# A change to a kernel

A Trainium2 kernel in raw Bass. Each change is traced through the code before it is run; then its result is given, and at the end why.

## The inputs

From the reference program:

~~~python
D_MODEL = 1024
BATCH = 1
SEQ = 256
DEPTH = 2
DEC_BATCH = 8
DEC_SEQ = 4
PAST_LEN = 256
PAGE_SIZE = 128
HEAD_DIM = 64
N_HEADS_A = 8
N_KV_A = 2
N_IDX_HEADS = 4
D_IDX = 64
IDX_TOPK_MAX = 256
N_HEADS_B = 8
N_KV_B = 2
MOBA_BLOCK = 256
MOBA_TOPK_MAX = 3
N_GROUPS = 4
EXPERTS_PER_GROUP = 8
N_EXPERTS = N_GROUPS * EXPERTS_PER_GROUP
D_EXPERT = 256
TOPK_IN_GROUP = 2
MOE_ROW_BLOCK = 128
ROPE_THETA = 10000.0
RMS_EPS = 1e-6
Q_BLOCK_DSA = 128
Q_BLOCK_MOBA = 32
WIDTH_A = N_HEADS_A * HEAD_DIM
KV_WIDTH_A = N_KV_A * HEAD_DIM
WIDTH_B = N_HEADS_B * HEAD_DIM
KV_WIDTH_B = N_KV_B * HEAD_DIM
IN_SPLITS = (WIDTH_A, KV_WIDTH_A, KV_WIDTH_A, N_IDX_HEADS * D_IDX, D_IDX, N_IDX_HEADS,
             WIDTH_B, KV_WIDTH_B, KV_WIDTH_B, D_MODEL, D_MODEL)
D_IN = sum(IN_SPLITS)
kernel_name = 'dsa_moba_hier_moe_decoder_step'
~~~

The reference program's inputs, by name, type and shape:

~~~text
x_prompt: float32 [1, 256, 1024]
x_sample: float32 [8, 4, 1024]
c_prompt: float32 [1, 1024]
c_sample: float32 [8, 1024]
cache_k_a: float32 [2, 20, 128, 2, 64]
cache_v_a: float32 [2, 20, 128, 2, 64]
cache_idx_k: float32 [2, 20, 128, 64]
cache_k_b: float32 [2, 20, 128, 2, 64]
cache_v_b: float32 [2, 20, 128, 2, 64]
page_table: int32 [8, 2]
w_ada: float32 [2, 1024, 6144]
b_ada: float32 [2, 6144]
g_mix: float32 [2, 1024]
w_in: float32 [2, 1024, 3908]
w_proj_a: float32 [2, 512, 1024]
w_proj_b: float32 [2, 512, 1024]
w_out: float32 [2, 1024, 1024]
g_ffn: float32 [2, 1024]
w_router_group: float32 [2, 1024, 4]
b_router_group: float32 [2, 4]
w_router_expert: float32 [2, 1024, 32]
b_router_expert: float32 [2, 32]
w_exp_gate: float32 [2, 32, 1024, 256]
w_exp_up: float32 [2, 32, 1024, 256]
w_exp_down: float32 [2, 32, 256, 1024]
g_final: float32 [1024]
~~~

## The kernel

This version passes the check below. Parts that the changes do not touch are left out, as marked.

~~~python
from contextlib import ExitStack
import concourse.bass as bass
import numpy as np
from concourse import mybir
F32 = mybir.dt.float32
I32 = mybir.dt.int32
ALU = mybir.AluOpType
ACT = mybir.ActivationFunctionType
AX = mybir.AxisListType.X
D = 1024
DEPTH = 2
NP, NB, TS = 256, 8, 4
NS = NB * TS
T = NP + NS
# ... lines 15 to 19 left out
N_EXP, D_EXP, N_GRP = 32, 256, 4
# ... lines 21 to 24 left out
KD = D // 128
# ... lines 26 to 28 left out
PAIR = 2048
RING = 12
PAIRS = 144
# ... lines 32 to 35 left out
P_PROJ, P_OUT, P_EXP = 40, 44, 48
TB = T // 3
SLOTS = 2 * T
BLK = 32
MAXBLK = T // BLK
SLOTP = SLOTS + BLK
SB = [(i * 128, min(128, SLOTS - i * 128)) for i in range((SLOTS + 127) // 128)]
C_ID, C_ROT, C_ONE, C_LOW, C_SUM, C_ROW = (i * 128 for i in range(6))
# ... lines 44 to 50 left out
C_END = C_REV + T
# ... lines 52 to 57 left out
CHUNKS = ["qi0", "qi1", "ki", "ka", "kb"] + [f"qa{i}" for i in range(4)] + [f"qb{i}" for i in range(4)]
UNITS = [("b", 0, 0), ("b", 0, 1), ("b", 1, 0), ("b", 1, 1), ("b", 2, 0),
         ("a", 0, 0), ("a", 0, 1), ("a", 1, 0), ("a", 1, 1), ("a", 2, 0)]
# ... lines 61 to 70 stand in the diff
            "wrow", "L0.0", "L0.1", "L1.0", "L1.1", "Ls", "v0", "v1", "vt", "score"]
    for i, c in enumerate(CHUNKS[5:]):
        jobs += [f"p.{c}"] + (["v2"] if i == 0 else [])
    for i in range(len(UNITS) + 1):
# ... lines 75 to 83 left out
        if i:
            jobs += [f"o{i - 1}"]
    for m in range(KD):
# ... lines 87 to 98 stand in the diff
NBANK = 4
def stream(l):
    dense = [(l, pair) for pair in range(P_QI, P_EXP)]
    if l == 0:
        dense = [(l, P_MOD0 + k) for k in range(KD)] + dense
# ... lines 104 to 119 stand in the diff
    def __init__(self, full, drained, psum):
        self.full, self.drained, self.psum = full, drained, psum
        self.place = {job: (i % NBANK, i // NBANK) for i, job in enumerate(PLAN)}
    def ap(self, l, name):
        return self.psum[self.place[l, name][0]][:, :]
# ... lines 125 to 127 left out
    def wait_full(self, eng, l, name):
        b, i = self.place[l, name]
        eng.wait_ge(self.full[b], i + 1)
    def wait_drained(self, eng, l, name):
        b, i = self.place[l, name]
        eng.wait_ge(self.drained[b], i + 2)
    def filled(self, ins, l, name):
        ins.then_inc(self.full[self.place[l, name][0]], 1)
    def done(self, ins, l, name):
        ins.then_inc(self.drained[self.place[l, name][0]], 1)
class Signal:
    def __init__(self, sem, per, ahead=0):
        self.sem, self.ahead, self.n, self.l = sem, ahead, 0, 0
        self.per = per if isinstance(per, tuple) else (per,) * DEPTH
    def begin(self, l):
        assert l == 0 or self.n == self.per[l - 1], (self.sem.name, self.n)
        self.l, self.n = l, 0
    def up(self, ins):
        self.n += 1
        assert self.n <= self.per[self.l], (self.sem.name, self.n)
        ins.then_inc(self.sem, 1)
    def wait(self, eng, l, n=None):
        n = self.per[l] if n is None else n
        eng.wait_ge(self.sem, sum(self.per[:l]) + n + self.ahead)
    def wait_so_far(self, eng, l):
        assert l == self.l
        self.wait(eng, l, self.n)
def begin(l, *signals):
    for signal in signals:
        signal.begin(l)
def bc(ap, shape):
    return ap.to_broadcast(shape)
def decoder_trunk(nc, wstream, small, consts, pages, page_table, x_in, c_in, gfin,
                  y_out, ka_out, kb_out, ki_out, vp_out, vs_out):
    with ExitStack() as ctx:
        def sb(name, shape, dt=F32):
            return ctx.enter_context(nc.sbuf_tensor(name, shape, dt))
        def sem(name):
            return ctx.enter_context(nc.semaphore(name))
# ... lines 167 to 173 left out
        cs = sb("cs", [128, C_END])
# ... lines 175 to 186 left out
        table = sb("table", [1, 2, N_EXP + 1], I32)
        ptab = sb("ptab", [1, NB * PAGES], I32)
        dest = sb("dest", [128, 16, 3])
        cnt = sb("cnt", [128, 4, N_EXP])
        mraw = sb("mraw", [128, 512])
        yb = sb("yb", [128, 256])
        within_slots = sb("within_slots", [128, MAXBLK])
        fold = sb("fold", [128, 32])
# ... lines 195 to 197 left out
        def carve(at, *shape):
            n = int(np.prod(shape))
            a = work[:, at:at + n]
            if len(shape) == 2:
                return a.rearrange("p (a b) -> p a b", b=shape[1])
            if len(shape) == 3:
                return a.rearrange("p (a b c) -> p a b c", b=shape[1], c=shape[2])
            return a
        q = {c: carve(i * T, T) for i, c in enumerate(["qi0", "qi1"] + CHUNKS[5:])}
        q.update(ki=ki[:, :], ka=ka[:, :], kb=kb[:, :])
# ... lines 208 to 212 left out
        probsN = carve(19008, 256)
        bias_a = [carve(19264, 128), carve(0, 256), carve(256, T)]
        idx = [carve(7488, 128), carve(7616, 256), carve(7872, T)]
# ... lines 216 to 245 stand in the diff
        cleared = sem("cleared")
        extra_w = [sem(f"extra_w{i}") for i in range(EXTRA)]
# ... lines 248 to 253 left out
        rows_out = sem("rows_out")
        y_stored = sem("y_stored")
        zeroed = sem("zeroed")
        slots_made = sem("slots_made")
# ... lines 258 to 264 stand in the diff
        hits, comb_ready, combined = sem("hits"), sem("comb_ready"), sem("combined")
# ... lines 266 to 268 left out
        mods = Signal(sem("mods"), (3, 1))
        sq = Signal(sem("sq"), 2 * KD, KD)
        ss = Signal(sem("ss"), 2, 1)
        mean = Signal(sem("mean"), 2)
        root = Signal(sem("root"), 2)
        sq_added = Signal(sem("sq_added"), KD - 2)
        norm1 = Signal(sem("norm1"), (4 + KD // 2, 4 + KD))
        norm2 = Signal(sem("norm2"), 1)
        shift = Signal(sem("shift"), 2)
        shift_kept = Signal(sem("shift_kept"), 1)
        shifted = Signal(sem("shifted"), 2)
        logits = Signal(sem("logits"), 1)
        spread_rms = Signal(sem("spread_rms"), 1)
        rms_kept = Signal(sem("rms_kept"), 1)
        scaled = Signal(sem("scaled"), 2 + KD)
        counted = Signal(sem("counted"), 1)
        next_done = Signal(sem("next_done"), (1, 0))
        next_kept = Signal(sem("next_kept"), (1, 0))
        normed = Signal(sem("normed"), (KD // 2 + KD, KD + KD))
        xgain = Signal(sem("xgain"), 2 * KD)
        cosed = Signal(sem("cosed"), len(CHUNKS), 1)
        roped = Signal(sem("roped"), len(CHUNKS), 1)
        turned_in = Signal(sem("turned_in"), len(CHUNKS))
        padded = Signal(sem("padded"), 12)
        ix = Signal(sem("ix"), IX)
        soft = Signal(sem("soft"), sum(SOFT))
        exps = Signal(sem("exps"), sum(EXPS))
        merged = Signal(sem("merged"), 8)
        xmix = Signal(sem("xmix"), 8)
        route = Signal(sem("route"), ROUTE)
        rexp = Signal(sem("rexp"), 2)
        padded_x = Signal(sem("padded_x"), 1)
        xmoe = Signal(sem("xmoe"), 1)
# ... lines 302 to 308 stand in the diff
        ident = cs[:, C_ID:C_ID + 128]
        ones = cs[:, C_ONE:C_ONE + 128]
        cos, sin = cs[:, C_COS:C_COS + T], cs[:, C_SIN:C_SIN + T]
        cbias = [cs[:, C_CB0:C_CB0 + 128], cs[:, C_CB1:C_CB1 + 256], cs[:, C_SM:C_SM + T]]
        def hold(eng, count):
            eng.reg_alu(count, count, 0, ALU.max)
        def diag(t, rows0, rows, at=0, width=16):
# ... lines 316 to 322 left out
        def _(sp):
            sp.dma_start(sc[:, :, :], c_in).then_inc(cond_in, 16)
            sp.dma_start(x[:, :, :], x_in).then_inc(start_in, 16)
            sp.dma_start(cs[:, :], consts).then_inc(start_in, 16)
            def load_pages(of, w0, n, s):
                for b in range(NB):
                    for p in range(PAGES):
                        page = sp.value_load(ptab[0:1, b * PAGES + p:b * PAGES + p + 1], min_val=0, max_val=POOL - 1)
# ... lines 331 to 336 stand in the diff
            for i, (l, pair) in enumerate(STREAM):
# ... lines 338 to 345 stand in the diff
                    load_pages(pages1_at[i], 0, 3, pages1_in)
                if i in pages2_at:
                    banks.wait_full(sp, pages2_at[i], "o4")
                    load_pages(pages2_at[i], 3, 2, pages2_in)
                if i >= RING:
                    sp.wait_ge(w_free, i - RING + 1)
                sp.dma_start(ring[:, i % RING, :], wstream[l * PAIRS + pair]).then_inc(w_in[i % RING], 16)
        @block.gpsimd
        def _(g):
            nc.gpsimd.memset(qpad_i[:, :, :], 0.0).then_inc(zeroed, 1)
            nc.gpsimd.memset(qpad[:, :, :], 0.0).then_inc(zeroed, 1)
            nc.gpsimd.memset(yb[:, :], 0.0).then_inc(zeroed, 1)
# ... lines 358 to 361 left out
            for i in range(1, 4):
                part = within_slots[i * BLK:(i + 1) * BLK, :]
                nc.gpsimd.tensor_scalar(part, part, -1.0 * i * BLK, None, ALU.add).then_inc(slots_made, 1)
                g.wait_ge(slots_made, i + 1)
            g.sem_inc(cosed.sem, 1)
            g.wait_ge(zeroed, 4)
            def step(signal, ins):
                signal.up(ins)
                signal.wait_so_far(g, l)
            seen = g.alloc_register("pool_blocks")
            g.reg_mov(seen, 0)
            for l in range(DEPTH):
                g.dma_start(sm[:, l, :], small[l]).then_inc(small_in, 16)
# ... lines 375 to 381 stand in the diff
                        roped.wait(g, l, i - 1)
                    else:
                        roped.wait(g, l, 0)
                    step(cosed, nc.gpsimd.tensor_tensor(ropecos[i % 2], q[c], cos, ALU.mult))
                    if c == "kb":
                        for n in range(NIDX):
                            k, p0 = n // 2, (n % 2) * HD
                            roped.wait(g, l, 2)
# ... lines 390 to 392 left out
                for br in "ba":
                    roped.wait(g, l)
# ... lines 395 to 397 left out
                    for j in range(GQ):
                        step(padded, nc.gpsimd.tensor_copy(
                            diag(qpad, 0, 128, j * TS, TS),
                            q[f"q{br}{j}"][:, NP:T].rearrange("p (c b t) -> p c b t", b=2, t=TS)))
                for m in range(1, KD - 1):
# ... lines 403 to 409 stand in the diff
                hs = by_seq(h[:, :, NP:T], KD)
# ... lines 411 to 420 stand in the diff
                    nblk = g.value_load(table[0:1, 1, bass.ds(e, 1)], min_val=1, max_val=MAXBLK)
# ... lines 422 to 430 stand in the diff
            mm = nc.tensor.matmul
            for b in range(NBANK):
                pe.sem_inc(banks.drained[b], 1)
            pe.sem_inc(gu_done, 1)
            pe.sem_inc(hdn_ready, 1)
            pe.wait_ge(start_in, 16 * 2)
            seen = pe.alloc_register("pe_blocks")
# ... lines 438 to 443 stand in the diff
                pe.wait_ge(sq.sem, k + 1)
# ... lines 445 to 450 left out
            for l in range(DEPTH):
                begin(l, ss, shift, logits, spread_rms, counted, next_done)
                def weights(pair, of=l):
                    i = AT[of, pair]
                    pe.wait_ge(w_in[i % RING], 16 * (i // RING + 1))
                    return ring[:, i % RING, :]
                def job(name):
                    assert PLAN[len(issued)] == (l, name), (PLAN[len(issued)], name)
                    issued.append(name)
                    banks.wait_free(pe, l, name)
                    return banks.ap(l, name)
# ... lines 462 to 473 left out
                def filled(ins, name):
                    banks.filled(ins, l, name)
                    free_used()
# ... lines 477 to 505 left out
                def turn_modulation(raw, name):
                    ps = job(name)
                    if raw == "next":
                        next_kept.wait(pe, l)
                    else:
                        banks.wait_drained(pe, l, raw)
                    for j in range(4):
                        last = nc.tensor.transpose(ps[:, j * 128:(j + 1) * 128], mraw[:, j * 128:(j + 1) * 128], ident)
                    filled(last, name)
# ... lines 515 to 726 left out
                def route_logits(k):
                    xgain.wait(pe, l, 2 * (k + 1))
                    for tb in range(3):
                        last = mm(py[0:TB, tb * 36:(tb + 1) * 36], h[:, k, tb * TB:(tb + 1) * TB],
                                  sm[:, l, S_WR + k * 36:S_WR + (k + 1) * 36], start=(k == 0 and tb == 0), stop=(k == KD - 1),
                                  skip_group_check=True)
# ... lines 733 to 745 left out
                for tb in range(3):
                    mm(pgut[0:TB, tb:tb + 1], sq_sum[:, tb * TB:(tb + 1) * TB], ones[:, 0:1], start=(tb == 0), stop=False,
                       skip_group_check=True)
                sq.wait(pe, l, KD)
                for tb in range(3):
                    last = mm(pgut[0:TB, tb:tb + 1], sqt[1][:, tb * TB:(tb + 1) * TB], ones[:, 0:1], start=False, stop=True,
                              skip_group_check=True)
# ... lines 753 to 770 left out
                route.wait(pe, l, R_HOT)
# ... lines 772 to 781 left out
                for i, n in enumerate(TURNS):
                    if i % 3 == 0:
                        normed.wait(pe, l, normed.per[l] - KD + 4 * (i // 3 + 1))
# ... lines 785 to 812 stand in the diff
                        banks.wait_drained(pe, l, f"bc{i}")
# ... lines 814 to 817 left out
                def expert_weight(e, i, rounds=0):
                    j = 3 * e + i
                    if j in APART:
                        pe.wait_ge(extra_w[APART.index(j)], 16 * (l + 1))
                        return extra[APART.index(j)]
                    at = AT[l, P_EXP + j]
                    pe.wait_ge(w_in[at % RING], rounds * 16 + 16 * (at // RING + 1))
                    return ring[:, at % RING, :]
                def combine(n, last_one=False):
                    pe.wait_ge(y_kept, n + 1)
# ... lines 828 to 836 left out
                def down(n, e, rounds=0):
                    w = expert_weight(e, 2, rounds)
                    pe.wait_ge(hdn_ready, n + 1)
                    for f in range(2):
                        for c in range(4):
                            last = mm(py[32 * c:32 * c + 32, 0:256], hdn[:, f, :], w[:, f * D + c * 256:f * D + (c + 1) * 256],
                                      start=(f == 0), stop=(f == 1), skip_group_check=True)
# ... lines 844 to 869 stand in the diff
                        clear()
# ... lines 871 to 876 stand in the diff
                    if held:
                        if e:
                            pe.wait_ge(y_done, pe.snap(seen, min_val=1, max_val=200))
# ... lines 880 to 895 stand in the diff
                pe.sem_inc(w_free, 1)
# ... lines 897 to 903 stand in the diff
                    mm(pgu[:, 0:NP], ones, squared[:, m, 0:NP], start=(m == 0), stop=(m == KD - 1))
# ... lines 905 to 910 left out
        def _(a):
# ... lines 912 to 916 left out
            act(sc[:, :, :], sc[:, :, :], ACT.Silu).then_inc(silu_c, 1)
# ... lines 918 to 920 left out
            seen = a.alloc_register("act_blocks")
            a.reg_mov(seen, 0)
            for l in range(DEPTH):
                def copy_out(name, out, src):
                    banks.wait_full(a, l, name)
                    banks.done(act(out, src, ACT.Copy), l, name)
# ... lines 927 to 947 left out
                def raw(c):
# ... lines 949 to 954 left out
                    for p0 in range(0, 128, HD):
                        act(swapped[i % 3][p0:p0 + 32, :], ps[p0 + 32:p0 + 64, 0:T], ACT.Copy, scale=-1.0)
                        ins = act(swapped[i % 3][p0 + 32:p0 + 64, :], ps[p0:p0 + 32, 0:T], ACT.Copy)
# ... lines 958 to 983 left out
                for i in range(len(UNITS) + 1):
# ... lines 985 to 1012 left out
                    if i == 6:
# ... lines 1014 to 1017 left out
                        for out, src in ((ka_out[l], ka[:, :]), (kb_out[l], kb[:, :]), (ki_out[l], ki[0:HD, :]),
                                         (vp_out[l].rearrange("n p c -> p n c"), v[:, 0:2, :]), (vs_out[l], v[0:NS, 2, :])):
                            a.dma_start(out, src).then_inc(rows_out, 16)
                shift.wait(a, l, 1)
                shift_kept.up(act(shw, py[0:NCOND, 112:148], ACT.Copy))
                for k in range(KD):
                    xmix.wait(a, l, k + 1)
                    if k > 1:
                        sq_added.wait(a, l, max(1, k - 2))
# ... lines 1027 to 1030 left out
                for k in range(KD):
                    scaled.wait(a, l, 2 + k + 1)
# ... lines 1033 to 1035 left out
                route.wait(a, l, 5)
                ex = rt[2][0:TB, 0:12]
                rexp.up(act(ex, rt[1][0:TB, 0:12], ACT.Exp))
                route.wait(a, l, R_GAP)
                rexp.up(act(dest[0:TB, 6, :], dest[0:TB, 5, :], ACT.Exp))
# ... lines 1041 to 1050 stand in the diff
                    with a.Fori(0, nblk) as b:
# ... lines 1052 to 1059 stand in the diff
                act(gu[:, 0:256], pzs[:, 0:256], ACT.Copy).then_inc(zs_kept, 1)
                for k in range(KD):
                    zp.wait(a, l, k + 1)
# ... lines 1063 to 1069 stand in the diff
                a.wait_ge(final, 2 + k + 4)
                a.dma_start(y_out[:, k:k + 4, :], h[:, k:k + 4, :]).then_inc(y_stored, 16)
            a.wait_ge(y_stored, 16 * 2)
            a.wait_ge(rows_out, DEPTH * 16 * 5)
        @block.vector
        def _(d):
            V = nc.vector
            d.sem_inc(roped.sem, 1)
            d.sem_inc(y_kept, 1)
            d.sem_inc(comb_ready, 1)
            d.wait_ge(start_in, 16 * 2)
            d.wait_ge(extra_in, 16 * 2)
            V.tensor_reduce(fold[:, :], ident.rearrange("p (c s) -> p s c", c=4), AX, ALU.add).then_inc(fold_made, 1)
            V.tensor_copy(seqs[:, :].rearrange("p (b t) -> p b t", t=TS),
                          bc(ident[0:NCOND, 1:NCOND].unsqueeze(2), [NCOND, NB, TS])).then_inc(seqs_made, 1)
# ... lines 1085 to 1091 stand in the diff
                    ss.wait(d, l, 0)
                    mean.up(V.tensor_scalar(rms[:, :], pgu[:, 0:T], 1.0 / D, EPS, ALU.mult, ALU.add))
# ... lines 1094 to 1107 left out
                def gain(which, of, g0, s0):
                    mods.up(V.scalar_tensor_tensor(gsc[:, which, :, :], mod[:, s0:s0 + KD, :], 1.0,
                                                   bc(sm[:, of, g0:g0 + KD].unsqueeze(2), [128, KD, NCOND]), ALU.add, ALU.mult))
                    mods.wait_so_far(d, l)
# ... lines 1112 to 1137 left out
                def step(ins):
                    ix.up(ins)
                    ix.wait_so_far(d, l)
# ... lines 1141 to 1252 left out
                def r(ins):
                    route.up(ins)
                    route.wait_so_far(d, l)
# ... lines 1256 to 1276 left out
                shifted.wait(d, l)
# ... lines 1278 to 1284 left out
                route.wait_so_far(d, l)
# ... lines 1286 to 1293 left out
                ps = banks.ap(l, "rank")
# ... lines 1295 to 1300 stand in the diff
                banks.wait_drained(d, l, "rank")
                for i, oh in ((9, hot1), (10, hot2)):
                    r(V.tensor_tensor(tmp32, oh, d32, ALU.mult))
# ... lines 1304 to 1327 stand in the diff
                r(V.scalar_tensor_tensor(trio(3), trio(6), 1.0, trio(3), ALU.add, ALU.mult))
# ... lines 1329 to 1334 stand in the diff
                d.wait_ge(slots_made, 4)
# ... lines 1336 to 1349 stand in the diff
                    add_bias(0, l + 1, "next_t")
# ... lines 1351 to 1356 stand in the diff
                    with d.Fori(0, nblk) as b:
                        n = d.snap(seen, min_val=0, max_val=200)
                        at = d.snap(e * MAXBLK + b, min_val=0, max_val=N_EXP * MAXBLK - 1)
                        d.wait_ge(comb_ready, n + 1)
                        for i in range(2):
# ... lines 1362 to 1368 stand in the diff
                        d.wait_ge(y_done, n + 1)
                        V.tensor_copy(yb[:, :], py[:, 0:256]).then_inc(y_kept, 1)
# ... lines 1371 to 1373 left out
                for m in range(KD):
                    zp.up(V.scalar_tensor_tensor(x[:, m, 0:NP], banks.psum[m // 2][:, (m % 2) * NP:(m % 2 + 1) * NP],
                                                 mod[:, GT2 + m, 0:1], x[:, m, 0:NP], ALU.mult, ALU.add))
# ... lines 1377 to 1383 stand in the diff
                xs_new = x[:, :, NP:T].rearrange("p (c i) s -> p c i s", i=2)
                xmoe.up(V.tensor_tensor(xs_new, xs_new, mraw[:, 0:256].rearrange("p (i c s) -> p c i s", i=2, c=4), ALU.add))
                if l + 1 < DEPTH:
                    begin(l + 1, norm1)
                    xmoe.wait_so_far(d, l)
                    norm1.up(V.tensor_tensor(hs, by_seq(x[:, :, NP:T], KD), bc(gsc[:, 0, :, 1:NCOND].unsqueeze(3), hs_shape), ALU.mult))
            ss.wait(d, DEPTH, 0)
# ... lines 1391 to 1425 left out
def kernel(x_prompt, x_sample, c_prompt, c_sample, cache_k_a, cache_v_a, cache_idx_k, cache_k_b, cache_v_b,
# ... lines 1427 to 1439 left out
    at = np.cumsum([0, 512, 128, 128, 256, 64, 4, 512, 128, 128, 1024, 1024])
# ... lines 1441 to 1487 left out
    ins = {"wstream": ws, "small": sm, "consts": constants(), "pages": pages,
# ... lines 1489 to 1500 left out
    def rows(a):
# ... lines 1502 to 1512 left out
~~~

## The check

Each version is built for the chip and then run in the instruction-level simulator with its race detector on. The run must end, and the outputs must be finite and agree with the reference within bounds. A version can fail by a data race, a semaphore race, a deadlock, NaN or inf, wrong values, a read of memory that it has not written, or a refusal by the build. The simulator fills memory that was never written with NaN and refuses most reads of bytes that still belong to an earlier tile. The race detector takes semaphore waits and drains, with what follows from them, as order. Queue order serves between TensorE's matmuls and transposes, except in the row-tile case below; on another engine it does not order a compute instruction's write after an earlier compute instruction's read, whatever the distance. It also counts as data races, when nothing orders them, two engines on one PSUM bank and 32-partition quadrant, reads included; two matmuls from different row tiles of one tiling mode into one bank and quadrant; and two Pool instructions in which different Q7 cores both read or both write the same 16 partitions, the cores being counted from each operand's start partition. A wait on an engine's compute instruction covers its earlier compute instructions. Most reads of SBUF or PSUM bytes last written under another tensor's name are refused, padding included.

## Change 1, to the kernel above

~~~diff
--- before.py
+++ after.py
@@ -61,10 +61,7 @@
 def turned(u):
     return 1 if UNITS[u][1] == 0 else 2
 BETWEEN = [[f"g{n}"] for n in range(16)] + [["mod1"], ["mt1"], ["mod2"], [], ["mt2"], []]
-GATHERS = [(k, hf) for hf in range(2) for k in range(KD)]
 TURNS = (0, 2, 4, 1, 3, 5)
-ROWS_AT = 4
-NEXT_AT = 10
 NEXT_EARLY = 3
 def plan(l):
     jobs = (["mod0", "mt0"] if l == 0 else []) + ["p.qi0", "p.qi1", "p.ki", "wt", "p.ka", "wi", "p.kb",
@@ -87,12 +84,8 @@
         jobs += [f"ya{m}", f"yb{m}"]
     jobs += [f"out{m}" for m in range(KD)]
     jobs += ["rank"] + [f"h{n}" for n in TURNS]
-    for i, (k, hf) in enumerate(GATHERS):
-        if i == ROWS_AT:
-            jobs += ["rows"]
-        if i == NEXT_AT and l + 1 < DEPTH:
-            jobs += ["next_t"]
-        jobs += [f"x{k}.{hf}"]
+    if l + 1 < DEPTH:
+        jobs += ["next_t"]
     jobs += [f"bc{i}" for i in range(4)]
     return jobs
 PLAN = [(l, name) for l in range(DEPTH) for name in plan(l)]
@@ -104,16 +97,16 @@
     if l + 1 < DEPTH:
         dense += [(l + 1, P_MOD0 + k) for k in range(KD)]
     return dense + [(l, P_EXP + j) for j in range(3 * N_EXP) if j not in APART]
-EXTRA = 4
+EXTRA = 6
 APART = range(RING, RING + EXTRA)
-EARLY, ROUND = 6, RING // 3
+EARLY, ROUND = 7, RING // 3
 LATE = EARLY + (N_EXP - EARLY) // ROUND * ROUND
 STREAM = [entry for l in range(DEPTH) for entry in stream(l)]
 AT = {entry: i for i, entry in enumerate(STREAM)}
 SOFT = [5 if u[1] == 2 else 7 for u in UNITS]
 EXPS = [2 if u[1] == 2 else 4 for u in UNITS]
 IX = 68
-R_HOT, R_GAP, R_SEL0, R_SEL, R_WTS, ROUTE = 23, 24, 38, 45, 60, 64
+R_HOT, R_GAP, R_COUNTS, R_SEL0, R_WTS, R_SEL, ROUTE = 23, 24, 27, 38, 42, 49, 53
 def soft_end(u):
     return sum(SOFT[:u + 1])
 class Banks:
@@ -216,30 +209,31 @@
         picked = carve(8160, T)
         lgb = mraw[0:TB, 0:108]
         shw = mraw[0:NCOND, 128:164]
-        sqt = [carve(608 + i * T, T) for i in range(2)]
-        sq_sum = carve(1216, T)
+        sqt = [carve(7488 + i * T, T) for i in range(2)]
+        sq_sum = carve(8064, T)
         ropecos = [carve(8448 + i * T, T) for i in range(2)]
         swapped = [carve(17984 + i * T, T) for i in range(3)]
         wparts = carve(9024, T)
         vparts = carve(9312, 256)
-        xsort = carve(0, KD, SLOTP)
-        squared = carve(0, KD, T)
+        squared = carve(6304, KD, T)
         drow = carve(4864, 4, T)
         slot = carve(4864 + 4 * T, N_EXP * MAXBLK)
         rt = [carve(4864 + i * 128, 128) for i in range(10)]
         hrow = carve(6304, 3, D)
-        xs = carve(6304, KD, BLK)
-        sg = carve(6560, 2, BLK)
-        hdn = carve(6624, 2, BLK)
-        gu = carve(6688, 512)
-        sel = carve(9376, 3, SLOTS)
-        extra = [carve(11200 + i * PAIR, PAIR) for i in range(EXTRA)]
+        xs = carve(2048, KD, BLK)
+        gu = carve(2304, 512)
+        xrow = v[:, 0, :]
+        sg, hdn = (v[:, 1, i * 2 * BLK:(i + 1) * 2 * BLK].rearrange("p (i s) -> p i s", i=2) for i in range(2))
+        sel = carve(9376, 3, SLOTP)
+        sel_block = v[0:TB, 1, 4 * BLK:7 * BLK].rearrange("p (t s) -> p t s", t=3)
+        extra = [carve(at, PAIR) for at in (11200, 13248, 15296, 17344, 0, 2816)]
         hflat = h[:, :, :].rearrange("p k t -> p (k t)")
-        rows4 = hflat[:, 0:4 * T].rearrange("p (i t) -> p i t", t=T)
         hit = [hflat[:, (4 + i) * T:(5 + i) * T] for i in range(2)]
         comb = hflat[:, 6 * T:7 * T]
         P = [ctx.enter_context(nc.psum_tensor(f"ps{i}", [128, 512], F32)) for i in range(8)]
         pgu, pgut, py, pzs = P[4:]
+        px = pgut
+        pgt = py[:, 256:256 + 4 * BLK]
         banks = Banks([sem(f"full{b}") for b in range(NBANK)], [sem(f"drained{b}") for b in range(NBANK)], P[:NBANK])
         w_in = [sem(f"w_in{s}") for s in range(RING)]
         w_free = sem("w_free")
@@ -258,7 +252,8 @@
         fold_made = sem("fold_made")
         seqs_made = sem("seqs_made")
         silu_c = sem("silu_c")
-        x_staged = sem("x_staged")
+        rows_taken, rows_kept, rows_turned, x_staged = sem("rows_taken"), sem("rows_kept"), sem("rows_turned"), sem("x_staged")
+        sel_staged = sem("sel_staged")
         gu_done, gu_kept, gut_done = sem("gu_done"), sem("gu_kept"), sem("gut_done")
         silu_done, hdn_ready = sem("silu_done"), sem("hdn_ready")
         y_done, y_kept = sem("y_done"), sem("y_kept")
@@ -302,7 +297,7 @@
         sqs = Signal(sem("sqs"), 1)
         xtmp = Signal(sem("xtmp"), 10)
         zp = Signal(sem("zp"), 8)
-        xtmp4 = Signal(sem("xtmp4"), 3)
+        tabled = Signal(sem("tabled"), 13)
         block = ctx.enter_context(nc.Block())
         def within(at):
             return nc.s_assert_within(at, 0, SLOTS, skip_runtime_bounds_check_because="blocks start inside the expert's slots")
@@ -331,6 +326,9 @@
                         src = pages[bass.ds(page + of * POOL, 1), :, w0 * 128:(w0 + n) * 128]
                         sp.dma_start(pg[:, b, 0:n, p * PAGE:(p + 1) * PAGE],
                                      src.rearrange("o p (n k) -> p (o n) k", n=n)).then_inc(s, 16)
+            def load_extra(of, j):
+                sp.dma_start(extra[j], wstream[of * PAIRS + P_EXP + APART[j]]).then_inc(extra_w[j], 16)
+            last_out = {AT[l, P_OUT + 3]: l for l in range(DEPTH)}
             first_projection = {AT[l, P_PROJ]: l for l in range(DEPTH)}
             pages1_at = {RING: 0, AT[1, P_QI] + RING: 1}
             pages2_at = {AT[l, P_GATE + 5] + RING: l for l in range(DEPTH)}
@@ -338,8 +336,12 @@
                 if i - RING in first_projection:
                     of = first_projection[i - RING]
                     banks.wait_drained(sp, of, f"o{len(UNITS) - 1}")
-                    for j in range(EXTRA):
-                        sp.dma_start(extra[j], wstream[of * PAIRS + P_EXP + APART[j]]).then_inc(extra_w[j], 16)
+                    for j in range(EXTRA - 1):
+                        load_extra(of, j)
+                if i - RING in last_out:
+                    of = last_out[i - RING]
+                    banks.wait_full(sp, of, f"out{KD - 1}")
+                    load_extra(of, EXTRA - 1)
                 if i in pages1_at:
                     if i == RING:
                         sp.wait_ge(extra_in, 16 * 2)
@@ -375,7 +377,7 @@
             g.wait_ge(start_in, 16 * 2)
             g.wait_ge(extra_in, 16 * 2)
             for l in range(DEPTH):
-                begin(l, sq_added, cosed, padded, padded_x, scaled)
+                begin(l, sq_added, cosed, padded, padded_x, scaled, tabled)
                 for i, c in enumerate(CHUNKS):
                     banks.wait_drained(g, l, f"p.{c}")
                     if i >= 2:
@@ -403,7 +405,7 @@
                     sq.wait(g, l, m + 1)
                     step(sq_added, nc.gpsimd.tensor_tensor(sq_sum, sqt[0] if m == 1 else sq_sum, sqt[m % 2], ALU.add))
                 xmix.wait(g, l)
-                step(padded_x, nc.gpsimd.memset(xsort[:, :, SLOTS:SLOTP], 0.0))
+                step(padded_x, nc.gpsimd.memset(sel[:, :, SLOTS:SLOTP], 0.0))
                 logits.wait(g, l)
                 rms_kept.wait(g, l)
                 step(scaled, nc.gpsimd.tensor_tensor(h[:, :, NP:T], h[:, :, NP:T], bc(rms[:, NP:T].unsqueeze(1), [128, KD, NS]), ALU.mult))
@@ -411,10 +413,18 @@
                 step(scaled, nc.gpsimd.tensor_tensor(hs, hs, bc(mod[:, SH2:SH2 + KD, 1:NCOND].unsqueeze(3), [128, KD, NB, TS]), ALU.add))
                 for k in range(KD):
                     scaled.up(nc.gpsimd.tensor_tensor(h[:, k, 0:NP], h[:, k, 0:NP], rms[:, 0:NP], ALU.mult))
-                route.wait(g, l)
-                for k in range(KD):
-                    for hf in range(2):
-                        banks.wait_drained(g, l, f"x{k}.{hf}")
+                route.wait(g, l, R_COUNTS)
+                step(tabled, nc.gpsimd.tensor_copy(table[:, 0, 0:N_EXP], cnt[0:1, 1, :]))
+                more = yb[0:1, :].rearrange("p (n e) -> p n e", e=N_EXP)
+                for n in range(1, MAXBLK):
+                    tabled.up(nc.gpsimd.tensor_scalar(more[:, n - 1], cnt[0:1, 0, :], n * BLK + 0.5, None, ALU.is_ge))
+                tabled.wait_so_far(g, l)
+                for n in (4, 2):
+                    step(tabled, nc.gpsimd.tensor_tensor(more[:, 0:n], more[:, 0:n], more[:, n:2 * n], ALU.add))
+                step(tabled, nc.gpsimd.tensor_tensor(more[:, 0], more[:, 0], more[:, 1], ALU.add))
+                step(tabled, nc.gpsimd.tensor_scalar(table[:, 1, 0:N_EXP], more[:, 0], 1.0, None, ALU.add))
+                route.wait(g, l, R_SEL)
+                g.wait_ge(rows_out, (l + 1) * (16 * 5))
                 hold(g, seen)
                 with g.Fori(0, N_EXP) as e:
                     first = g.value_load(table[0:1, 0, bass.ds(e, 1)], min_val=0, max_val=SLOTS)
@@ -422,9 +432,9 @@
                     with g.Fori(0, nblk) as b:
                         n = g.snap(seen, min_val=0, max_val=200)
                         at = within(first + b * BLK)
-                        g.wait_ge(gu_done, n + 1)
-                        nc.gpsimd.tensor_copy(xs[:, :, :], xsort[:, :, bass.ds(at, BLK)]).then_inc(x_staged, 1)
-                        g.wait_ge(x_staged, n + 1)
+                        g.wait_ge(rows_taken, n + l + 1)
+                        nc.gpsimd.tensor_copy(sel_block, sel[0:TB, :, bass.ds(at, BLK)]).then_inc(sel_staged, 1)
+                        g.wait_ge(sel_staged, n + 1)
                         g.reg_add(seen, seen, 1)
         @block.tensor
         def _(pe):
@@ -438,6 +448,7 @@
             pe.reg_mov(seen, 0)
             blocks = pe.alloc_register("pe_expert_blocks")
             blocks_ahead = pe.alloc_register("pe_expert_blocks_ahead")
+            pe.sem_inc(rows_taken, 1)
             def add_square(k):
                 return mm(pgu[:, 0:T], ones, h[:, k, :], start=(k == 0), stop=(k == KD - 1))
             for k in range(KD):
@@ -785,28 +796,34 @@
                     turn_h(n)
                 if l + 1 < DEPTH:
                     next_modulation(range(NEXT_EARLY, KD))
-                for i, (k, hf) in enumerate(GATHERS):
-                    if i == ROWS_AT:
-                        ps = job("rows")
-                        route.wait(pe, l, R_WTS)
-                        for tb in range(3):
-                            last = nc.tensor.transpose(ps[0:4, tb * TB:(tb + 1) * TB], dest[0:TB, 7:11, tb], ident[0:TB, 0:TB])
-                        filled(last, "rows")
-                    if i == NEXT_AT and l + 1 < DEPTH:
-                        turn_modulation("next", "next_t")
-                    ps = job(f"x{k}.{hf}")
-                    if k == 0:
-                        route.wait(pe, l, (R_SEL0, R_SEL)[hf])
-                        banks.wait_drained(pe, l, "h5")
+                def take_rows(picks):
                     for tb in range(3):
-                        last = mm(ps[:, 0:T], hrow[0:TB, tb, k * 128:(k + 1) * 128], sel[0:TB, tb, hf * T:(hf + 1) * T],
-                                  start=(tb == 0), stop=(tb == 2))
-                    filled(last, f"x{k}.{hf}")
+                        for c in range(4):
+                            last = mm(px[32 * c:32 * c + 32, 0:256], picks[:, tb, :],
+                                      hrow[0:TB, tb, c * 256:(c + 1) * 256], start=(tb == 0), stop=(tb == 2), skip_group_check=True)
+                    last.then_inc(rows_taken, 1)
+                def turn_rows():
+                    for i in range(2):
+                        last = nc.tensor.transpose(px[:, 256 + i * 128:256 + (i + 1) * 128], xrow[:, i * 128:(i + 1) * 128], ident)
+                    last.then_inc(rows_turned, 1)
+                route.wait(pe, l, R_SEL0)
+                padded_x.wait(pe, l)
+                for n in TURNS:
+                    banks.wait_drained(pe, l, f"h{n}")
+                take_rows(sel[0:TB, :, 0:BLK])
+                hold(pe, seen)
+                pe.wait_ge(rows_kept, pe.snap(seen, min_val=0, max_val=200) + l + 1)
+                turn_rows()
+                if l + 1 < DEPTH:
+                    turn_modulation("next", "next_t")
                 for i in range(4):
                     ps = job(f"bc{i}")
                     if i == 0:
-                        route.wait(pe, l)
-                    filled(mm(ps[:, 0:T], cs[0:4, C_ONE:C_ONE + 128], rows4[0:4, i, :], start=True, stop=True), f"bc{i}")
+                        route.wait(pe, l, R_WTS)
+                    for tb in range(3):
+                        last = mm(ps[:, tb * TB:(tb + 1) * TB], bc(dest[0:TB, 7 + i, tb:tb + 1], [TB, 128]), ident[0:TB, 0:TB],
+                                  start=True, stop=True)
+                    filled(last, f"bc{i}")
                 zbanks = [banks.psum[b] for b in range(NBANK)] + [pzs]
                 def clear():
                     for i in range(4):
@@ -844,26 +861,36 @@
                     last.then_inc(y_done, 1)
                 def up(ws):
                     n = pe.snap(seen, min_val=0, max_val=200)
-                    pe.wait_ge(x_staged, n + 1)
+                    pe.wait_ge(x_staged, n + l + 1)
                     for k in range(KD):
                         c = k % 4
                         last = mm(pgu[32 * c:32 * c + 32, :], xs[:, k, :], ws[k // 4][:, c * 512:(c + 1) * 512],
                                   start=(k < 4), stop=(k >= 4), skip_group_check=True)
                     last.then_inc(gu_done, 1)
                     return n
-                def turn_and_combine(n):
+                def turn_and_combine(n, last_block=False):
                     pe.wait_ge(gu_kept, n + 1)
+                    pe.wait_ge(y_kept, n + 1)
                     for i in range(4):
-                        last = mm(pgut[:, i * BLK:(i + 1) * BLK], gu[:, i * 128:(i + 1) * 128], fold[:, :], start=True, stop=True)
+                        last = mm(pgt[:, i * BLK:(i + 1) * BLK], gu[:, i * 128:(i + 1) * 128], fold[:, :], start=True, stop=True)
                     last.then_inc(gut_done, 1)
+                    pe.wait_ge(rows_kept, n + l + 2)
+                    if last_block:
+                        pe.sem_inc(rows_turned, 1)
+                    else:
+                        turn_rows()
                     combine(n)
                     pe.reg_add(seen, seen, 1)
-                def expert(e, next_blocks, rounds=0):
+                def take_next():
+                    pe.wait_ge(sel_staged, pe.snap(seen, min_val=0, max_val=200) + 2)
+                    take_rows(sel_block)
+                def expert(e, ahead, rounds=0):
                     ws = [expert_weight(e, i, rounds) for i in range(2)]
                     hold(pe, seen)
                     pe.reg_mov(blocks, blocks_ahead)
                     n = up(ws)
-                    pe.reg_mov(blocks_ahead, pe.value_load(next_blocks, min_val=1, max_val=MAXBLK))
+                    if ahead is not None:
+                        pe.reg_mov(blocks_ahead, pe.value_load(table[0:1, 1, ahead], min_val=1, max_val=MAXBLK))
                     if e:
                         down(n, e - 1, rounds)
                     else:
@@ -871,6 +898,7 @@
                     more = pe.snap(blocks, min_val=1, max_val=MAXBLK)
                     with pe.If(more > 1):
                         with pe.Fori(1, more) as b:
+                            take_next()
                             turn_and_combine(pe.snap(seen, min_val=0, max_val=200))
                             down(up(ws), e, rounds)
                     held = [j for j in range(3 * e - 1, 3 * e + 2) if j >= 0 and j not in APART]
@@ -880,16 +908,20 @@
                         else:
                             pe.wait_ge(gu_done, pe.snap(seen, min_val=0, max_val=200) + 2)
                         pe.sem_inc(w_free, len(held))
-                    turn_and_combine(pe.snap(seen, min_val=0, max_val=200))
-                ahead = pe.value_load(table[0:1, 1, 0:1], min_val=1, max_val=MAXBLK)
-                pe.reg_mov(blocks_ahead, ahead)
+                    if ahead is not None:
+                        take_next()
+                    else:
+                        pe.sem_inc(rows_taken, 1)
+                    turn_and_combine(pe.snap(seen, min_val=0, max_val=200), ahead is None)
+                tabled.wait(pe, l)
+                pe.reg_mov(blocks_ahead, pe.value_load(table[0:1, 1, 0:1], min_val=1, max_val=MAXBLK))
                 for e in range(EARLY):
-                    expert(e, table[0:1, 1, e + 1:e + 2])
+                    expert(e, slice(e + 1, e + 2))
                 with pe.Fori(0, (LATE - EARLY) // ROUND) as er:
                     for j in range(ROUND):
-                        expert(EARLY + j, table[0:1, 1, bass.ds(er * ROUND + EARLY + j + 1, 1)], er)
+                        expert(EARLY + j, bass.ds(er * ROUND + EARLY + j + 1, 1), er)
                 for e in range(LATE, N_EXP):
-                    expert(e, table[0:1, 1, e + 1:e + 2])
+                    expert(e, slice(e + 1, e + 2) if e + 1 < N_EXP else None)
                 total = pe.snap(seen, min_val=1, max_val=200)
                 down(total, N_EXP - 1)
                 pe.wait_ge(y_done, total)
@@ -897,7 +929,7 @@
                 combine(total, True)
                 pe.wait_ge(zs_kept, l + 1)
                 for i in range(2):
-                    last = nc.tensor.transpose(pgut[:, i * 128:(i + 1) * 128], gu[:, i * 128:(i + 1) * 128], ident)
+                    last = nc.tensor.transpose(py[:, 256 + i * 128:256 + (i + 1) * 128], gu[:, i * 128:(i + 1) * 128], ident)
                 last.then_inc(zs_turned, 1)
                 for m in range(KD):
                     sq.wait(pe, l, KD + m + 1)
@@ -1041,10 +1073,21 @@
                 if l + 1 < DEPTH:
                     next_done.wait(a, l)
                     next_kept.up(act(mraw[:, :], pzs[:, :], ACT.Copy))
-                for k, hf in GATHERS:
-                    copy_out(f"x{k}.{hf}", xsort[:, k, hf * T:(hf + 1) * T], banks.ap(l, f"x{k}.{hf}")[:, 0:T])
+                def keep_rows(n):
+                    a.wait_ge(rows_taken, n + 1)
+                    act(xrow, px[:, 0:256], ACT.Copy).then_inc(rows_kept, 1)
+                def stage_rows(n):
+                    a.wait_ge(rows_turned, n)
+                    act(xs.rearrange("p (c i) s -> p i c s", i=2), px[:, 256:512].rearrange("p (i c s) -> p i c s", i=2, c=4),
+                        ACT.Copy).then_inc(x_staged, 1)
+                a.wait_ge(rows_out, (l + 1) * (16 * 5))
+                hold(a, seen)
+                n = a.snap(seen, min_val=0, max_val=200)
+                keep_rows(n + l + 1)
+                stage_rows(n + l + 1)
                 for i in range(4):
                     copy_out(f"bc{i}", drow[:, i, :], banks.ap(l, f"bc{i}")[:, 0:T])
+                tabled.wait(a, l)
                 hold(a, seen)
                 with a.Fori(0, N_EXP) as e:
                     nblk = a.value_load(table[0:1, 1, bass.ds(e, 1)], min_val=1, max_val=MAXBLK)
@@ -1052,8 +1095,10 @@
                         n = a.snap(seen, min_val=0, max_val=200)
                         a.wait_ge(gu_done, n + 2)
                         act(gu, pgu[:, :], ACT.Copy).then_inc(gu_kept, 1)
+                        keep_rows(n + l + 2)
                         a.wait_ge(gut_done, n + 1)
-                        act(sg, pgut[:, 0:2 * BLK].rearrange("p (i s) -> p i s", i=2), ACT.Silu).then_inc(silu_done, 1)
+                        act(sg, pgt[:, 0:2 * BLK].rearrange("p (i s) -> p i s", i=2), ACT.Silu).then_inc(silu_done, 1)
+                        stage_rows(n + l + 2)
                         a.reg_add(seen, seen, 1)
                 total = a.snap(seen, min_val=1, max_val=200)
                 a.wait_ge(combined, total + l + 1)
@@ -1063,7 +1108,6 @@
                     sq.up(act(squared[:, k, 0:NP], x[:, k, 0:NP], ACT.Square))
                 xmoe.wait(a, l)
                 sqs.up(act(squared[:, :, NP:T], x[:, :, NP:T], ACT.Square))
-                a.wait_ge(rows_out, (l + 1) * (16 * 5))
             a.wait_ge(final, 1)
             act(rms[:, :], rms[:, :], ACT.Sqrt).then_inc(final_rt, 1)
             for k in range(0, KD, 4):
@@ -1085,7 +1129,7 @@
             seen = d.alloc_register("dve_blocks")
             d.reg_mov(seen, 0)
             for l in range(DEPTH):
-                begin(l, mods, mean, norm2, roped, turned_in, ix, soft, merged, xgain, xmix, route, xmoe, xtmp, xtmp4, zp, shifted)
+                begin(l, mods, mean, norm2, roped, turned_in, ix, soft, merged, xgain, xmix, route, xmoe, xtmp, zp, shifted)
                 if l == 0:
                     begin(l, norm1)
                 def scales():
@@ -1295,6 +1339,7 @@
                 r(V.tensor_copy(cnt[:, 0, :], pgut[:, 96:128]))
                 r(V.tensor_tensor_scan(cnt[:, 1, :], cs[:, C_ONE:C_ONE + N_EXP], cnt[:, 0, :], 0.0, ALU.mult, ALU.add))
                 r(V.tensor_tensor(cnt[:, 1, :], cnt[:, 1, :], cnt[:, 0, :], ALU.subtract))
+                assert route.n == R_COUNTS, route.n
                 banks.wait_full(d, l, "rank")
                 banks.done(V.tensor_tensor(d32, ps[0:TB, 0:96].rearrange("p (t c) -> p t c", t=3),
                                            bc(cnt[0:TB, 1, :].unsqueeze(1), [TB, 3, N_EXP]), ALU.add), l, "rank")
@@ -1304,24 +1349,16 @@
                     r(V.tensor_reduce(trio(i), tmp32, AX, ALU.add))
                 r(V.tensor_scalar(dest[0:TB, 11:13, :], dest[0:TB, 9:11, :], -1.0, float(T), ALU.mult, ALU.add))
                 rev = cs[0:TB, C_REV:C_REV + T]
-                for hf, seen_sel in enumerate((R_SEL0, R_SEL)):
+                def select_rows(hf):
                     part = slice(hf * T, (hf + 1) * T)
-                    if hf:
-                        r(V.tensor_scalar(dest[0:TB, 13:15, :], dest[0:TB, 9:11, :], -1.0, 2.0 * T, ALU.mult, ALU.add))
                     for tb in range(3):
                         route.up(V.tensor_scalar(sel[0:TB, tb, part], rev, dest[0:TB, 11 + 2 * hf, tb:tb + 1], None, ALU.is_equal))
                     route.wait_so_far(d, l)
                     for tb in range(3):
                         route.up(V.scalar_tensor_tensor(sel[0:TB, tb, part], rev, dest[0:TB, 12 + 2 * hf, tb:tb + 1],
                                                         sel[0:TB, tb, part], ALU.is_equal, ALU.add))
-                    assert route.n == seen_sel, route.n
-                route.wait_so_far(d, l)
-                r(V.tensor_copy(table[:, 0, 0:N_EXP], cnt[0:1, 1, :]))
-                r(V.tensor_scalar(cnt[0:1, 2, :], cnt[0:1, 0, :], BLK + 0.5, 1.0, ALU.is_ge, ALU.add))
-                for n in range(2, MAXBLK):
-                    r(V.scalar_tensor_tensor(cnt[0:1, 2, :], cnt[0:1, 0, :], n * BLK + 0.5, cnt[0:1, 2, :], ALU.is_ge, ALU.add))
-                r(V.tensor_copy(table[:, 1, 0:N_EXP], cnt[0:1, 2, :]))
-                r(V.tensor_copy(table[:, 1, N_EXP:N_EXP + 1], cs[0:1, C_ONE:C_ONE + 1]))
+                select_rows(0)
+                assert route.n == R_SEL0, route.n
                 rexp.wait(d, l, 1)
                 r(V.tensor_reduce(trio(3), e4, AX, ALU.add))
                 rexp.wait(d, l)
@@ -1329,6 +1366,10 @@
                 r(V.reciprocal(trio(7), trio(3)))
                 r(V.tensor_tensor(trio(8), trio(7), trio(6), ALU.mult))
                 assert route.n == R_WTS, route.n
+                r(V.tensor_scalar(dest[0:TB, 13:15, :], dest[0:TB, 9:11, :], -1.0, 2.0 * T, ALU.mult, ALU.add))
+                select_rows(1)
+                assert route.n == R_SEL, route.n
+                route.wait_so_far(d, l)
                 shape = [128, N_EXP, MAXBLK]
                 own = slot.rearrange("p (e b) -> p e b", b=MAXBLK)
                 within_e = bc(within_slots[:, :].unsqueeze(1), shape)
@@ -1336,14 +1377,8 @@
                 r(V.tensor_tensor(own, within_e, bc(cnt[:, 0, :].unsqueeze(2), shape), ALU.is_ge))
                 r(V.scalar_tensor_tensor(own, own, 4.0 * SLOTS, within_e, ALU.mult, ALU.add))
                 r(V.tensor_tensor(own, own, bc(cnt[:, 1, :].unsqueeze(2), shape), ALU.add))
-                banks.wait_full(d, l, "rows")
-                for i in range(4):
-                    ins = V.tensor_scalar(rows4[0:4, i, :], banks.ap(l, "rows")[0:4, 0:T], ident[0:4, i:i + 1], None, ALU.mult)
-                    if i < 3:
-                        xtmp4.up(ins)
-                banks.done(ins, l, "rows")
-                banks.wait_drained(d, l, "rows")
-                xtmp4.wait_so_far(d, l)
+                for n in TURNS:
+                    banks.wait_drained(d, l, f"h{n}")
                 r(V.memset(comb, 0.0))
                 assert route.n == ROUTE, route.n
                 if l + 1 < DEPTH:
@@ -1351,6 +1386,7 @@
                     gain(0, l + 1, S_GM, SC1)
                 for i in range(4):
                     banks.wait_drained(d, l, f"bc{i}")
+                tabled.wait(d, l)
                 hold(d, seen)
                 with d.Fori(0, N_EXP) as e:
                     nblk = d.value_load(table[0:1, 1, bass.ds(e, 1)], min_val=1, max_val=MAXBLK)
@@ -1362,7 +1398,7 @@
                             V.scalar_tensor_tensor(hit[i], drow[:, 2 + i, :], slot[:, bass.ds(at, 1)], drow[:, i, :],
                                                    ALU.is_equal, ALU.mult).then_inc(hits, 1)
                         d.wait_ge(silu_done, n + 1)
-                        V.tensor_tensor(hdn, sg, pgut[:, 2 * BLK:4 * BLK].rearrange("p (i s) -> p i s", i=2), ALU.mult).then_inc(hdn_ready, 1)
+                        V.tensor_tensor(hdn, sg, pgt[:, 2 * BLK:4 * BLK].rearrange("p (i s) -> p i s", i=2), ALU.mult).then_inc(hdn_ready, 1)
                         d.wait_ge(combined, n + l + 1)
                         d.wait_ge(hits, n + n + 2)
                         V.tensor_tensor(comb, hit[0], hit[1], ALU.add).then_inc(comb_ready, 1)
@@ -1377,7 +1413,7 @@
                 d.wait_ge(zs_turned, l + 1)
                 zs = mraw[:, 0:256].rearrange("p (i c b t) -> p i c b t", i=2, c=4, t=TS)
                 for i in range(2):
-                    xtmp.up(V.tensor_tensor(zs[:, i], pgut[:, i * 128:(i + 1) * 128].rearrange("p (c b t) -> p c b t", c=4, t=TS),
+                    xtmp.up(V.tensor_tensor(zs[:, i], py[:, 256 + i * 128:256 + (i + 1) * 128].rearrange("p (c b t) -> p c b t", c=4, t=TS),
                                             bc(mod[:, GT2:GT2 + KD, 1:NCOND].rearrange("p (c i) b -> p i c b", i=2)[:, i].unsqueeze(3),
                                                [128, 4, NB, TS]), ALU.mult))
                 xtmp.wait_so_far(d, l)
~~~

### Trace

1. Hunks in order.
- The plan drops the `x{k}.{hf}` and `rows` jobs; `next_t` now stands before `bc0..3`.
- `EXTRA` 4→6, so `APART` = 12..17; `EARLY` 6→7. The route constants are renumbered.
- Carves: `sqt`, `sq_sum`, `squared`, `xs`, `gu` and `sel` (padded to 608) move, and two new extras sit at 0 and 2816. `xrow`, `sg`, `hdn` and `sel_block` lie in `v`.
- PSUM: `px` is the `pgut` bank, and `pgt` is `py[:,256:384]`.
- Semaphores: `rows_taken`, `rows_kept`, `rows_turned`, `sel_staged`, `tabled`; `x_staged` moves to ScalarE.
- SP loads extra 5 after `out7`.
- Pool builds `table` in `yb` and stages `sel_block`.
- PE takes and turns rows for each block; `bc` matmuls read `dest`.
- ScalarE keeps and stages rows; VectorE reorders the route and reads `pgt`; `zs` turns in `py`.

2. Route counts. From 27: four operations for rows 9 and 10 give 31, the `11:13` scalar 32, `select_rows(0)` 38 = `R_SEL0`. Reduce, fused op, reciprocal and product give 42 = `R_WTS`. The `13:15` scalar gives 43, `select_rows(1)` 49 = `R_SEL`, three `own` operations and the memset 53 = `ROUTE`. For `tabled`: 1+8+2+1+1 = 13, as declared. The asserts hold.

3. Weights. Experts 4 and 5 use j=12..17, all apart. `EARLY`=7 gives `LATE` = 7+24 = 31. In the loop, `down(e-1)` for e=7 uses j=20, a ring entry; a round takes 12 entries = `RING`, so `rounds*16` stays right. `held` is [0,1] at e=0, [11] at e=4, empty at e=5, [18,19] at e=6, and triples after that. With the last `sem_inc(w_free, 1)` the sum is 90 = 96-6. The lookahead at er=5, j=3 reads entry 31; e=31 passes None. Nothing reads the unwritten entry 32.

4. Does the row pipeline count right? Let N be layer 0's blocks.
- `rows_taken` starts at 1 and the first take makes 2; `keep_rows(1)` waits for 2.
- `rows_kept`=1 meets 0+0+1. `rows_turned`=1 meets `stage_rows(1)`. `x_staged`=1 meets `up(0)`.
- Block 0: Pool trip 0 passes on 1, trip 1 waits for 2, so `sel_staged`=2 meets `take_next`'s 0+2. The take makes 3; `keep_rows(2)` waits for 3; the turn waits for `rows_kept` 2.
- Middle block n: Pool trip n+2 waits for n+3, reached by the take of n+1, so `sel_block` is not overwritten under that read.
- Last block: the bare increments bring `rows_taken` to N+2 and `rows_turned` to N+1, which ScalarE's final trip expects.
- Layer 1: Pool waits for N+2, `keep_rows(N+2)` for N+3, `stage_rows` for N+2, and `up(N)` for `x_staged` N+2. Each matches.

5. Can a bare PE `sem_inc` overtake an unfinished matmul's increment? It is a sequencer action. Before the `rows_taken` one, the previous `turn_and_combine` waited on `rows_kept` for the last real take. Before the `rows_turned` one, `up` waited on `x_staged`, which follows the last real turn. Neither overtakes.

6. `px` bank. `take_next` follows `up(n)`, which waited for `x_staged` n+l+1, so ScalarE has finished reading both halves. `turn_rows` waits `rows_kept`. The last trip's dummy stage reads old written data, and PE's `zs_kept` wait follows it before that bank is reused. The take's four column groups begin in separate quadrants, so `start=(tb == 0)` clears only its own quadrant's bits.

7. `py` now holds y and `pgt`. Could PE write `pgt` while VectorE copies y? The new `pe.wait_ge(y_kept, n + 1)` waits for trip n-1's copy. That trip needs `y_done` n, supplied by a `down` issued before this turn, so no cycle arises. `down(n)` waits `hdn_ready` n+1, after both readers of the previous `pgt`. The final `zs` transposes follow the wait on the last y copy in `combine(total, True)`, if that wait is `y_kept` total+1 as its printed first line says.

8. Layout. Row (32c+s), column i*128+d is feature (2c+i)*128+d. After the turn it sits at column i*128+32c+s, and `"p (c i) s -> p i c s"` stores it at k=2c+i. Block 0 starts at slot 0, which `sel[..., 0:BLK]` covers under `R_SEL0`. A block at slot 576 reads the padding, memset by Pool and closed by `padded_x`.

9. `bc` now waits only for `R_WTS`, and ScalarE then writes `drow` at 4864..6016, over `rt[0..8]`. VectorE's route operations after `R_WTS` read `rev`, `dest`, `cnt`, `within_slots`, `sel` and `slot`, none there by the printed lines. PE reads `dest` rows 7..10 while VectorE writes 13 and 14. The broadcast column times identity yields each token's value on 128 partitions, at most 96 columns per matmul. Legal shapes.

10. `v` reuse. `v` is still being stored by DMA, so ScalarE and Pool both wait for `rows_out` (l+1)*80, and layer 1's five DMAs come later. `hdn` follows `silu_done`. Offsets 0..64, 64..128, 128..224 are disjoint. Closed.

11. `yb` as Pool scratch: partition 0 holds small counts when combine 0 reads it against a zero `comb`, so the product is 0. PE and VectorE wait for `tabled`. The Pool arithmetic sits on partition 0, one core, with steps between dependent operations; nblk = 1 + #(count ≥ 32n+0.5), n=1..8, at most 9. VectorE's `tabled.wait` also guards `cnt` for the next layer.

12. Work columns. `sel` ends at 9376+1824 = 11200. Extra 4 is 0..2048, `xs` 2048..2304, `gu` ..2816, extra 5 ..4864, where `drow` begins. `hrow` and `squared` share 6304 on; squares start after `combined`. `squared` reaches 8608, into `ropecos`; Pool's next write there waits for `p.qi0` drained, after PE's read. Whether 0..2048 is dead at `o9` and where `pg` lies stand in omitted lines; the printed `q` users have ended, and `sqt` was moved out.

13. Deadlock in the transition? PE takes, waits `rows_kept`, turns, then `next_t`, then `bc`. ScalarE does `next_kept`, keep, stage, then the `bc` copies. VectorE drains `next_t` after the route, needing only the h drains and `tabled`, then waits for `bc`. The order is consistent. SP's wait for `out7` needs weights already issued 12 entries earlier.

14. Forecast: a pass. The riskiest access is `pgt` inside the y bank, closed by `pe.wait_ge(y_kept, n + 1)`. The remaining risk is a hidden occupant of the moved work columns, a data race if present.

Verdict before the run: it passes the check (chance of passing: 79 in 100).

### Result

The version failed with a data race.

~~~text
RaceCondition: Single-core race (core 0)
READ(h) without proper synchronization with prior op WRITE(h) which is DVE instruction #815, but this READ is only synchronized with DVE instructions through #811.
Prior Instruction I-11127 : DVE Memset wait:S[drained0]>=65 out=[dt.float32@h_set+1728:[[2304, 128], [1, 288]]] mode=Const constant=0  update:S[route]++1
Current Instruction I-6830 :  PE Matmult wait:S[comb_ready]>=R[PE_tmp_6815] out=[dt.float32@ps0_set:[[512, 128], [1, 256]]] in=[dt.float32@h_set+1728:[[2304, 32], [1, 256]], dt.float32@yb_set:[[256, 32], [1, 128]]] start_tensor_calc=False stop_tensor_calc=False tile_size=(32, 128) tile_position=(0, 0) 
~~~

## Trying a fix

In the message a PE matmul waiting on `comb_ready` reads `h_set+1728`, which is `comb` at 6*T, with `yb` as moving operand: `combine`. VectorE instruction #815, the memset of `comb`, is the prior write; PE is synchronized only through #811. The memset is route count 53, `ROUTE`. `comb_ready` starts at 1 and stands at the earlier blocks' total plus 1 later, so the `comb_ready` wait of each layer's first combine passes without the memset. Before the change `bc0` took `route.wait(pe, l)`; the change lowered it to `R_WTS`, 42. `tabled` reaches back only to `R_COUNTS`, and the staged rows, through Pool, to `R_SEL`, 49. Step 11 took `comb` as zero without that order. PE needs the full route count once per layer before the experts; putting it back at `bc0` would undo the earlier start.

~~~diff
--- before.py
+++ after.py
@@ -915,4 +915,5 @@
                     turn_and_combine(pe.snap(seen, min_val=0, max_val=200), ahead is None)
                 tabled.wait(pe, l)
+                route.wait(pe, l)
                 pe.reg_mov(blocks_ahead, pe.value_load(table[0:1, 1, 0:1], min_val=1, max_val=MAXBLK))
                 for e in range(EARLY):
~~~

The wait for all 53 route operations puts the memset before the first combine of both layers. No cycle arises: up to the memset VectorE needs the h drains, the rank drain and `rexp`, all supplied before this point, while its drain of `next_t` and its waits for `bc0..3` come after it. No count or space changes. The remaining risk is a later fault that the first one hid, mainly in the moved work columns or in layer 1. Chance of passing: 80 in 100.

The patched version passed the check.

The pass confirms that `route.wait(pe, l)` after `tabled.wait(pe, l)` closes the race; the patched version was not run on a chip. It cures the fault. The full count also holds the first `up` and `clear()` behind the memset, an overlap given up, since only the first `combine` needs it. One correction: "`yb` as moving operand" is false. `yb`, 128 columns wide, is stationary, and `comb`, 256 columns, is moving.

## Why change 1 failed

Engines are ordered only by semaphores. The Trainium skill's overview says so and calls unsynchronised access to the same memory a real hazard, so a chip could read old `h` data as `comb`. How often a chip would do so was not measured. Before the change, the full `route.wait(pe, l)` at `bc0` stood ahead of every combine of its layer and so covered the clear.

The trace in hindsight. Step 11 went wrong: "combine 0 reads it against a zero `comb`, so the product is 0". The zero was assumed, and no line was named that orders the memset before PE's read.

Step 9 recorded that "`bc` now waits only for `R_WTS`" but checked only `drow`, `dest` and nearby buffers. It did not list what the old full wait had covered between counts 42 and 53 of the route, the clear of `comb` among it.

The printed `d.sem_inc(comb_ready, 1)`, the memset just before `assert route.n == ROUTE, route.n`, and the absence of any later printed PE wait on `route` showed the gap, which the patched version fills. Step 14 therefore picked the wrong risk in `pgt`. The counts in steps 2 to 4 recount correctly. Step 1 says that `sel` moves, but it keeps its start at 9376 and only grows to 608 columns a row, as step 12 counts it. Step 13 has a slip without effect on the result: VectorE's `tabled.wait(d, l)` stands after its waits for `bc0..3`, so draining `next_t` does not need `tabled`.

To carry over. When a wait for a signal's last count is lowered to an earlier one, list every access between the two counts, reads as well as writes, and for each later access of the waiting engine, or of an engine ordered through it, that conflicts with one of them find another chain of waits that orders the two. A wait that is already met by a semaphore's priming at the start, or by the previous layer's increments, does not order a first read after an initialising write that comes after those increments.
